# A change to a kernel

A Trainium2 kernel in raw Bass. Each change is traced through the code before it is run; then its result is given, and at the end why.

## The inputs

From the reference program:

~~~python
D_MODEL = 1024
BATCH = 1
SEQ = 1024
DEPTH = 1
DEC_BATCH = 8
DEC_SEQ = 1
PAST_LEN = 2048
PAGE_SIZE = 128
HEAD_DIM = 64
A_HEADS = 8
KV_HEADS = 2
GROUP = A_HEADS // KV_HEADS
CMP_STRIDE = 16
CMP_LEN = 2 * CMP_STRIDE
SEL_BLOCK = 64
N_SELECT = 16
WINDOW = 512
Q_BLOCK = 128
ATTN_SCALE = HEAD_DIM ** -0.5
B_HEADS = 8
B_DK = 128
B_DV = 64
HGRN_CHUNK = 32
D_FF = 4 * D_MODEL
DEEPNORM_ALPHA = (2.0 * DEPTH) ** 0.25
DEEPNORM_BETA = (8.0 * DEPTH) ** -0.25
LN_EPS = 1e-5
NEG = -1e30
FORCE = 1e6
Q_A = A_HEADS * HEAD_DIM
KV_A = 2 * KV_HEADS * HEAD_DIM
GATE_A = 3 * A_HEADS
Q_B = B_HEADS * B_DK
F_B = B_HEADS * B_DK
I_B = B_HEADS * B_DV
G_B = B_HEADS * B_DV
MERGE = 2 * D_MODEL
SPLITS = (Q_A, KV_A, KV_A, KV_A, GATE_A, Q_B, F_B, I_B, G_B, MERGE)
D_IN = Q_A + 3 * KV_A + GATE_A + Q_B + F_B + I_B + G_B + MERGE
kernel_name = 'nsa_hgrn2_deepnorm_hybrid_step'
~~~

The reference program's inputs, by name, type and shape:

~~~text
x_prompt: float32 [1, 1024, 1024]
x_sample: float32 [8, 1, 1024]
cache_cmp_kv: float32 [1, 160, 128, 2, 2, 64]
cache_sel_kv: float32 [1, 160, 128, 2, 2, 64]
cache_win_kv: float32 [1, 8, 512, 2, 2, 64]
state_hgrn: float32 [1, 8, 8, 128, 64]
page_table: int32 [8, 16]
w_in: float32 [1, 1024, 6424]
cmp_w: float32 [1, 2, 32, 64, 64]
cmp_pos: float32 [1, 2, 32, 64]
hgrn_lb_logits: float32 [2, 1024]
hgrn_norm_g: float32 [1, 64]
w_br_a: float32 [1, 512, 1024]
w_br_b: float32 [1, 512, 1024]
w_out: float32 [1, 1024, 1024]
ln1_g: float32 [1, 1024]
ln1_b: float32 [1, 1024]
w_up: float32 [1, 1024, 4096]
w_down: float32 [1, 4096, 1024]
ln2_g: float32 [1, 1024]
ln2_b: float32 [1, 1024]
~~~

## The kernel

This version passes the check below. Parts that the changes do not touch are left out, as marked.

~~~python
from contextlib import ExitStack
import numpy as np
import concourse.bass as bass
from concourse import mybir
F32 = mybir.dt.float32
F32R = mybir.dt.float32r
BF16 = mybir.dt.bfloat16
I32 = mybir.dt.int32
U32 = mybir.dt.uint32
ALU = mybir.AluOpType
ACT = mybir.ActivationFunctionType
AX = mybir.AxisListType
P = 128
D = 1024
KD = D // P
SEQ = 1024
NQ = SEQ // P
NB = 8
T = SEQ + NB
HD = 64
GROUPS = 2
PAGES = 16
PAST = 2048
STRIDE = 16
NCMP_P = SEQ // STRIDE
NCMP_S = PAST // STRIDE
CMP_LEN = 32
WINDOW = 512
SEL_BLOCK = 64
N_SELECT = 16
NBLK_S = PAST // SEL_BLOCK + 1
HG = 8
DV = 64
CH = 32
NCH = SEQ // CH
F_FF = 4096
NEG = -1e30
FORCE = 1e6
LN_EPS = 1e-5
ALPHA = 2.0 ** 0.25
NROW = NB * 8
C_QA, C_GLA, C_QB = 0, 1280, 1304
C_FB, C_IB, C_GB, C_MG = C_QB + 1024, C_QB + 2048, C_QB + 2560, C_QB + 3072
CONSTS = {}
def constants():
    parts = {}
    def put(name, a):
        full = np.zeros((P, int(np.prod(a.shape[1:]))), np.float32)
        full[:a.shape[0]] = a.reshape(a.shape[0], -1)
        parts[name] = full
# ... lines 51 to 73 left out
    at, out = 0, []
# ... lines 75 to 79 left out
def positions():
    end = STRIDE * np.arange(NCMP_P) + CMP_LEN - 1
    return np.concatenate([np.arange(SEQ), end, end]).astype(np.float32)[None, :]
def block_order():
    b = np.arange(NBLK_S)
    return np.ascontiguousarray(np.broadcast_to(b[None, None, :] < b[None, :, None], (16, NBLK_S, NBLK_S)), np.float32)
def decode_biases():
    slope = 2.0 ** -(np.arange(NROW) % 8 + 1.0)
    l, c = np.arange(STRIDE), np.arange(NCMP_S)
    sel = slope[:, None, None] * (STRIDE * c[None, None, :] + l[None, :, None] - PAST)
    wpos = PAST - WINDOW + 4 * np.arange(P)[None, None, :] + np.arange(4)[None, :, None]
    win = np.where(PAST - wpos < WINDOW, slope[:, None, None] * (wpos - PAST), NEG)
    cmp = np.where(c < NCMP_S - 1, slope[:, None] * (STRIDE * c + CMP_LEN - 1 - PAST), NEG)
    zero = np.zeros((NROW, 1))
    return np.concatenate([sel.reshape(NROW, -1), zero, win.reshape(NROW, -1), zero, cmp], axis=1).astype(np.float32)
class Steps:
    def __init__(self, eng, sem):
        self.eng, self.sem, self.n = eng, sem, 0
    def __call__(self, ins):
        ins.then_inc(self.sem, 1)
        self.n += 1
        self.eng.wait_ge(self.sem, self.n)
def hybrid_step(nc, x_p, x_s, c_cmp, c_sel, c_win, state, table, w_in, cmp_w, cmp_pos, lb_logits, norm_g,
                w_br_a, w_br_b, w_out, ln1_g, ln1_b, w_up, w_down, ln2_g, ln2_b, consts, kpos, dbias, before_d,
                y_p, y_s_out, cmp_p, sel_p, win_p, hg_p, cmp_s, sel_s, win_s, hg_s):
    with ExitStack() as ctx:
        def sb(name, shape, dt=F32):
            return ctx.enter_context(nc.sbuf_tensor(name, shape, dt))
        def sem(name):
            return ctx.enter_context(nc.semaphore(name))
        NC_ = consts.shape[1]
        K = sb("consts_sb", [P, NC_])
        def const(name, rows=P):
            at, n = CONSTS[name]
            return K[0:rows, at:at + n]
        ident = const("ident")
        at, n = CONSTS["cmpmask"]
        masks = sb("masks", [P, at + n], BF16)
        def mask(name, i=0, n=P):
            at = CONSTS[name][0] + i * n
            return masks[:, at:at + n]
# ... lines 121 to 124 left out
        WR = 4
        wring_at = (nc.sbuf_base + 31) // 32 * 32
        wring = sb("wring", [P, WR, KD, P])
        ARENA = 32200
        arena_at = (nc.sbuf_base + 31) // 32 * 32
        arena = sb("arena", [P, ARENA])
        PS = ctx.enter_context(nc.psum_tensor("PS", [P, 8, 512], F32))
        def rounded(name, base, at, *dims):
            assert base + 4 * (at + int(np.prod(dims))) <= arena_at + 4 * ARENA
            return nc.alloc_sbuf_tensor_at(name, [P, *dims], F32R, offset=base + 4 * at)
        def view(at, *dims, rows=P):
            n = int(np.prod(dims))
            assert at + n <= ARENA, (at, n)
            v = arena[0:rows, at:at + n]
            names = "abcd"[:len(dims)]
            if len(dims) > 1:
                v = v.rearrange(f"p ({' '.join(names)}) -> p {' '.join(names)}",
                                **{names[i]: dims[i] for i in range(1, len(dims))})
            return v
        o = 0
        gates = view(o, NQ + 1, 24); o += (NQ + 1) * 24
        cw2 = view(o, 2, 8, P); o += 2 * 8 * P
        cpos = view(o, 2, 16); o += 32
        cb = view(o, 2, rows=HD); o += 2
        small = view(o, 64); o += 64
        kvd = view(o, 768, rows=NB); o += 768
        qbd = view(o, NB, NROW); o += NB * NROW
# ... lines 152 to 162 left out
        PT = [view(o, 2, 512)]
# ... lines 164 to 168 left out
        o_q1 = o; o += SEQ
        pr = view(o, 2, SEQ); o += 2 * SEQ
        o_kvtok = o_kept + 10 * T
        xhA = rounded("x_high_att", arena_at, o_kvtok, KD, T)
        xl = rounded("x_low", xT_at, 0, KD, T)
        whA = rounded("w_high_att", arena_at, o_kvtok + KD * T, 2, KD, P)
        wl = rounded("w_low", wring_at, 0, WR, KD, P)
        k1 = rounded("k_high_twice", arena_at, o_k, 2, 2, SEQ)
        k2 = [[rounded(f"k_low{br}{g}", arena_at, o_kept + tile * T, SEQ) for g, tile in enumerate(tiles)]
              for br, tiles in enumerate(((7, 6), (9, 8)))]
        kc1 = rounded("kc_high_twice", arena_at, o_kc, 2, NCMP_P)
        kc2 = rounded("kc_low", arena_at, o, 2, NCMP_P)
        q1 = [rounded("q_high_low0", arena_at, o_q, SEQ), rounded("q_high_low1", arena_at, o_q1, SEQ)]
        q2 = [rounded("q_high0", arena_at, o_q + SEQ, SEQ), rounded("q_high1", arena_at, o_kept + 4 * T, SEQ)]
        ph = sem("phase_done")
        c_in, mk_act = sem("consts_loaded"), sem("masks_ready")
        x_in = [sem(f"x_in{i}") for i in range(3)]
        xt_ps, xt_act, xt_dve = sem("xt_turned"), sem("xt_copied_act"), sem("xt_copied_dve")
        w_in_s = [sem(f"w_loaded{i}") for i in range(WR)]
        u_ps, u_act = sem("unit_chunk_ready"), sem("unit_chunk_copied")
        wh_act, wl_dve = sem("weight_high_parts"), sem("weight_low_parts")
        x_dve, x_pool = sem("x_whole_again_dve"), sem("x_whole_again_pool")
        kt_ps, kt_dve = sem("kv_turned"), sem("kv_copied")
        kv_out, shift_out = sem("kv_stored"), sem("window_shifted")
        cw_in = sem("cmp_weights_loaded")
        cp_ps, cp_act, cp_dve = sem("cmp_parts_ready"), sem("cmp_copied_act"), sem("cmp_steps_dve")
        kc_act, kc_dve = sem("compressed_k_high"), sem("compressed_k_low")
        ka_act, ka_dve, ka_pool, pos_in = sem("k_high_staged"), sem("k_low_staged"), sem("positions_staged"), sem("positions_loaded")
        q_s, ss_ps, e_act, m_dve, p_dve, q_row = (sem("q_staged"), sem("scores_ready"), sem("exp_done"), sem("max_done"),
                                      sem("probs_scaled"), sem("slope_row_set"))
        dch = sem("dve_steps")
        t_ps, t_act, t_dve, pv_ps, o_act = (sem("probs_turned"), sem("probs_copied_act"), sem("probs_copied_dve"),
                                            sem("pv_groups_done"), sem("attn_out_copied"))
        def toks(t):
            return P if t < NQ else NB
        wv = w_in[0].rearrange("(k p) c -> p k c", p=P)
        wv = (wv[:, 0:4], wv[:, 4:8])
        units = [(wv, C_QA + P * i, P, hA[:, i, :], ACT.Copy) for i in range(10)]
        units += [(wv, C_GLA, 24, hG, ACT.Sigmoid)]
        NU_ATT = len(units)
        CHUNKS = [(T // 3 * i, T // 3) for i in range(3)]
        def unit_out(x, m, cn):
            return PS[0:m, x % 5, 0:cn]
        NJ = 16 * NQ
        NOUT = 4 * NQ
        def job(j):
            pair, i, wc, two = j // 32, j // 4 % NQ, j // 2 % 2, j % 2
            return 2 * pair + two, i, wc
        def blocks(j):
            h, i, wc = job(j)
            if not wc:
                return [(0, P * b, P, P * b) for b in range(i + 1)]
            lo = max(0, i - 4)
            return [(1, P * b, P, P * (b - lo)) for b in range(lo, i + 1)] + [(2, 0, NCMP_P, 640)]
        def groups(j):
            bl = blocks(j)
            return [bl[:4]] + ([bl[4:]] if len(bl) > 4 else [])
        first_group = [0]
        second_groups = [0]
        for j in range(NJ):
            first_group.append(first_group[-1] + len(groups(j)))
            second_groups.append(second_groups[-1] + len(groups(j)) - 1)
        def evacuations(gr):
            full = sum(n == P for _, _, n, _ in gr)
            return [(P, 0, P * full)] * (full > 0) + [(NCMP_P, P * full, P * (full + 1))] * (full < len(gr))
        def exps(j):
            return 6 * (j // 4) + (1, 2, 4, 6)[j % 4]
        NSEL, NWIN = PAST + 1, WINDOW + 1
# ... lines 237 to 264 left out
        before = view(o, NBLK_S, NBLK_S, rows=16)
# ... lines 266 to 270 left out
        def xt_of(n, c, par, g):
            return xt2[HD * par:HD * (par + 1), n % 2, 1024 * c:1024 * (c + 1)].rearrange(
                "p (q g n) -> p q g n", q=4, g=2)[:, :, g, :]
# ... lines 274 to 311 left out
        U_IB, U_H = NU_ATT, NU_ATT + 8
# ... lines 313 to 322 left out
        BY_ACT = (0, 1, 4, 5, 6, 7)
        def wstep(h, s):
            return 20 * (h // 2) + 9 * (h % 2) + s
        wsteps = [(h, s) for h in range(HG) for s in range(11 if h % 2 else 9)]
        for i, (h, s) in enumerate(wsteps):
            assert wstep(h, s) == i
        def copied(i):
            mine = wsteps[i][1] in BY_ACT
            return (w_act if mine else w_dve), sum((s in BY_ACT) == mine for _, s in wsteps[:i + 1])
        xr = view(0, 2, D)
        mT = view(4 * T, KD, T)
# ... lines 334 to 356 left out
        NG = F_FF // (2 * P)
        U_M = len(units)
# ... lines 359 to 362 left out
        U_U = len(units)
# ... lines 364 to 367 left out
        NM = 3 * KD
# ... lines 369 to 382 left out
        def unit_done(n):
            if n < U_M:
                return u_ps, 3 * (n + 1)
            if n < U_U:
                i, part = (n - U_M) // 3, (n - U_M) % 3
                return g_ps, 4 * (3 * i + 2) + (1, 2, 4)[part]
            return u_ps, 3 * (n + 1 - (U_U - U_M))
        SPLITS_M, SPLITS_U = NU_ATT, NU_ATT + 2 * KD
        block = ctx.enter_context(nc.Block())
        @block.sync
        def _(sp):
            def load_unit(n):
                v, c, m, _, _ = units[n]
                if n >= WR:
                    sp.wait_ge(*unit_done(n - WR))
                for half in range(2):
                    sp.dma_start(wring[:, n % WR, 4 * half:4 * half + 4, 0:m], v[half][:, :, c:c + m]
                                 ).then_inc(w_in_s[n % WR], 16)
            sp.dma_start(K[:, :], consts).then_inc(c_in, 16)
            sp.dma_start(posrow, kpos).then_inc(pos_in, 16)
            for t in range(NQ + 1):
                if t >= 3:
                    sp.wait_ge(xt_ps, 2 * (t - 2))
                src = x_p[0, P * t:P * (t + 1), :] if t < NQ else x_s[:, 0, :]
                sp.dma_start(xs[0:toks(t), t % 3, :], src).then_inc(x_in[t % 3], 16)
                if t < WR:
# ... lines 409 to 446 left out
            for b in range(NB):
                n = 32 + b
                if b < 2:
                    sp.wait_ge(v_s, 15 + b)
                    sp.wait_ge(d_ps, 2 * 16 * 2 + 2 * (15 + b))
                else:
                    sp.wait_ge(d_ps, 96 + b - 1)
                sp.dma_start(raw[:, b % 2, 0:1024].rearrange("p (l c) -> p l c", l=4),
# ... lines 455 to 489 left out
            for t in range(NQ + 1):
                if t >= 2:
                    sp.wait_ge(f_dve, t - 1)
                src = x_p[0, P * t:P * (t + 1), :] if t < NQ else x_s[:, 0, :]
                sp.dma_start(xr[0:toks(t), t % 2, :], src).then_inc(xr_in[t % 2], 16)
            for g in range(NG):
# ... lines 496 to 508 left out
            for t in range(NQ + 1):
                sp.wait_ge(y_s, t + 1)
                dst = y_p[0, P * t:P * (t + 1), :] if t < NQ else y_s_out[:, 0, :]
                sp.dma_start(dst, x1[0:toks(t), t, :]).then_inc(y_out, 16)
            sp.wait_ge(y_out, 16 * (NQ + 1))
        def split_product(pe, out, wh, wlow, xh, xlow):
            tiles = len(wh)
            for k in range(tiles):
                for i, (w, x) in enumerate(((wh[k], xh[k]), (wh[k], xlow[k]), (wlow[k], xh[k]))):
                    mm = pe.matmul(out, w, x, start=(k == 0 and i == 0), stop=(k == tiles - 1 and i == 2))
            return mm
        def split_high(act, n, dst):
            m = units[n][2]
            act.wait_ge(w_in_s[n % WR], 32 * (n // WR + 1))
            act.activation(dst[:, :, 0:m], wring[:, n % WR, :, 0:m], ACT.Copy).then_inc(wh_act, 1)
        def split_low(dve, n, q, high):
            m = units[n][2]
            dve.wait_ge(wh_act, q + 1)
            dve.tensor_tensor(wl[:, n % WR, :, 0:m], wring[:, n % WR, :, 0:m], high[:, :, 0:m].bitcast(F32), ALU.subtract
                              ).then_inc(wl_dve, 1)
        def unit_matmuls(pe, n):
            v, c, m, _, _ = units[n]
            pe.wait_ge(w_in_s[n % WR], 32 * (n // WR + 1))
            for ci, (c0, cn) in enumerate(CHUNKS):
# ... lines 533 to 535 left out
                if n < NU_ATT:
                    mm = split_product(pe, unit_out(x, m, cn), [whA[:, n % 2, k, 0:m] for k in range(KD)],
                                       [wl[:, n % WR, k, 0:m] for k in range(KD)],
                                       [xhA[:, k, c0:c0 + cn] for k in range(KD)],
                                       [xl[:, k, c0:c0 + cn] for k in range(KD)])
                else:
                    for k in range(KD):
                        mm = pe.matmul(unit_out(x, m, cn), wring[:, n % WR, k, 0:m], xT[:, k, c0:c0 + cn],
# ... lines 544 to 546 left out
        def _(pe):
# ... lines 548 to 593 left out
            def scores(j):
                h, i, wc = job(j)
                if j % 16 == 0:
                    pe.wait_ge(q_s, 4 * (j // 16 + 1))
                    pe.wait_ge(q_row, 4 * (j // 16 + 1))
                if j % 64 == 0:
                    pe.wait_ge(ka_act, 2 * (h // 4 + 1))
                    pe.wait_ge(ka_dve, 4 * (h // 4 + 1))
                    pe.wait_ge(ka_pool, (2, 5)[h // 4])
                if j == 0:
                    pe.wait_ge(mk_act, 1)
                if j == 2:
                    pe.wait_ge(kc_act, 1)
                    pe.wait_ge(kc_dve, 2)
                    pe.wait_ge(ka_pool, 3)
                if j >= 2:
                    pe.wait_ge(e_act, exps(j - 2))
                qa, qb = q1[h % 2][:, P * i:P * (i + 1)], q2[h % 2][0:65, P * i:P * (i + 1)]
                g = h // 4
                if not wc:
                    spans = [(0, g, k0, min(512, P * (i + 1) - k0), k0) for k0 in range(0, P * (i + 1), 512)]
                else:
                    lo, n = P * max(0, i - 4), P * min(i + 1, 5)
                    spans = [(1, g, lo + k0, min(512, n - k0), k0) for k0 in range(0, n, 512)]
                n = spans[-1][3] + spans[-1][4]
                adds = [(n - P, mask("causal"))] + ([(0, mask("winlow"))] if wc and i >= 4 else [])
                for br, g, k0, n, col in spans:
                    out = PS[:, 2 * (j % 2) + col // 512, col % 512:col % 512 + n]
                    pe.matmul(out, qa, k1[:, br, g, k0:k0 + n], start=True, stop=False)
                    mine = [(c, m) for c, m in adds if col <= c < col + n]
                    mm = pe.matmul(out, qb, k2[br][g][0:65, k0:k0 + n], start=False, stop=True)
                    for c, m in mine:
                        mm = pe.matmul(PS[:, 2 * (j % 2) + c // 512, c % 512:c % 512 + P], mask("ident"), m, start=False,
                                       stop=True, skip_group_check=True)
                if wc:
                    pe.matmul(PS[:, 2 * (j % 2) + 1, 128:128 + NCMP_P], qa, kc1[:, g, :], start=True, stop=False)
                    mm = pe.matmul(PS[:, 2 * (j % 2) + 1, 128:128 + NCMP_P], qb, kc2[0:65, g, :], start=False, stop=True)
                    mm = pe.matmul(PS[:, 2 * (j % 2) + 1, 128:128 + NCMP_P], mask("ident"), mask("cmpmask", i, NCMP_P), start=False, stop=True,
                                   skip_group_check=True)
                mm.then_inc(ss_ps, 1)
            def turn(j, gi):
                h, i, wc = job(j)
                if gi == 0:
                    pe.wait_ge(p_dve, j + 1)
                    if j >= 1:
                        pe.wait_ge(t_act, j)
                else:
                    if second_groups[j] >= 1:
                        pe.wait_ge(t_dve, second_groups[j])
                for b, (br, k0, n, col) in enumerate(groups(j)[gi]):
                    mm = pe.transpose(PS[0:n, 4 + gi, P * b:P * (b + 1)], pr[:, j % 2, col:col + n], ident)
                mm.then_inc(t_ps, 1)
            def pv(n):
                h, i, wc = job(2 * n)
                g, j1 = h // 4, 2 * n + 1
                pe.wait_ge(t_act, j1 + 1)
                pe.wait_ge(t_dve, second_groups[j1 + 1])
                if wc == 0 and n >= 4:
                    pe.wait_ge(o_act, n // 2 - 1)
                bl = blocks(2 * n)
                for b, (br, k0, r, col) in enumerate(bl):
                    if br == 2:
                        v = vcN[:, g, :]
                    else:
                        at = 384 + 256 * br + HD * g
                        v = kvtok[:, k0 // P, at:at + HD]
                    for two in range(2):
                        mm = pe.matmul(PS[HD * two:HD * (two + 1), 6 + i % 2, 0:P], v[0:r, :],
                                       PT[(2 * n + two) % 3][0:r, b // 4, P * (b % 4):P * (b % 4 + 1)],
                                       start=(wc == 0 and b == 0), stop=(wc == 1 and b == len(bl) - 1),
                                       skip_group_check=True)
                mm.then_inc(pv_ps, 1)
            scores(0)
            scores(1)
            for j in range(NJ + 1):
                if j + 2 < NJ:
                    scores(j + 2)
                if j < NJ:
                    for gi in range(len(groups(j))):
                        turn(j, gi)
# ... lines 674 to 678 left out
            pe.matmul(PS[:, 7, 0:NB], const("pagespread", PAGES), tabf, start=True, stop=True).then_inc(pe_r, 1)
            pe.matmul(PS[0:NROW, 6, 0:24], const("ownT", NB), gates[0:NB, NQ, :], start=True, stop=True).then_inc(pe_r, 1)
            def cmp_turn(n):
                pe.wait_ge(raw_in[n % 2], 16 * (n // 2 + 1))
                for a, (c, par, q) in enumerate((c, par, q) for c in range(2) for par in range(2) for q in range(4)):
                    if a % 4 == 0 and n >= 1:
                        pe.wait_ge((cx_act, cx_dve)[c], 4 * (n - 1) + 2 * (par + 1))
                    at = 256 * (2 * q + par) + P * c
                    mm = pe.transpose(PS[:, a // 4, P * (a % 4):P * (a % 4 + 1)], raw[:, n % 2, at:at + P], ident)
                    if a % 4 == 3:
                        mm.then_inc(d_ps, 1)
            def cmp_products(n):
                b, half = n // 2, n % 2
                pe.wait_ge(cx_act, 4 * (n + 1))
                pe.wait_ge(cx_dve, 4 * (n + 1))
                if half == 0 and b >= 2:
                    pe.wait_ge(vc_s, b - 1)
                for c in range(2):
                    for q in range(4):
                        mm = pe.matmul(PS[:, 4 + 2 * (b % 2) + c, 0:256], cw2[:, c, 4 * half + q, :],
                                       xt2[:, n % 2, 256 * (4 * c + q):256 * (4 * c + q + 1)],
                                       start=(half == 0 and q == 0), stop=(half == 1 and q == 3))
                mm.then_inc(dc_ps, 1)
# ... lines 702 to 721 left out
            def sel_turn(n):
                m = n - 16
                pe.wait_ge(raw_in[n % 2], 16 * (n // 2 + 1))
                for a in range(8):
                    if a % 4 == 0:
                        if m >= 1:
                            pe.wait_ge((d_act, d_dve)[a // 4], m)
                    mm = pe.transpose(PS[:, 4 + a // 4, P * (a % 4):P * (a % 4 + 1)],
                                      raw[:, n % 2, 256 * a:256 * a + P], ident)
                    if a % 4 == 3:
                        mm.then_inc(d_ps, 1)
            def sel_scores(m):
                b, half = m // 2, m % 2
                for s in range(2):
                    pe.wait_ge((d_act, d_dve)[s], m + 1)
                    pe.matmul(PS[0:NROW, 2 * half + s, :], qbd[:, b, :], ktd[:, s, :], start=(b == 0),
                              stop=(b == NB - 1)).then_inc(sc_ps, 1)
# ... lines 739 to 803 left out
            def wbank(h, s):
                i = wstep(h, s)
                if i >= 3:
                    pe.wait_ge(*copied(i - 3))
                return 5 + i % 3
            def turn_out(h):
                pe.wait_ge(on_s, h + 1)
                for s in (9, 10):
                    bank = wbank(h, s)
                    for j in range(4):
                        mm = pe.transpose(PS[:, bank, P * j:P * (j + 1)], onb[:, 4 * (s - 9) + j, :], ident)
                    mm.then_inc(w_ps, 1)
# ... lines 816 to 901 left out
            def turn_x1(t):
                n = toks(t)
                pe.wait_ge(x1_s, t + 1)
                for half in range(2):
                    if t >= 2:
                        pe.wait_ge(x1l_dve, 2 * (t - 2) + half + 1)
                    for j in range(4):
                        k = 4 * half + j
                        mm = pe.transpose(PS[:, 4 + 2 * (t % 2) + half, P * j:P * j + n], x1[0:n, t, P * k:P * (k + 1)],
                                          ident[0:n, 0:n])
                    mm.then_inc(xt1_ps, 1)
# ... lines 913 to 928 left out
            def up(i):
                n = U_U + i
                pe.wait_ge(wl_dve, SPLITS_U + i + 1)
                for ci, (c0, cn) in enumerate(CHUNKS):
                    x = 3 * i + ci
                    if x >= 5:
                        pe.wait_ge(relu_act, x - 4)
                    split_product(pe, unit_out(x, P, cn), [whM[:, i % 2, k] for k in range(KD)],
                                  [wl[:, n % WR, k] for k in range(KD)], [x1h[:, k, c0:c0 + cn] for k in range(KD)],
                                  [xl[:, k, c0:c0 + cn] for k in range(KD)]).then_inc(u_ps, 1)
# ... lines 939 to 958 left out
        def _(act):
# ... lines 960 to 970 left out
            def unit_copy(n):
                v, c, m, dst, fn = units[n]
                for ci, (c0, cn) in enumerate(CHUNKS):
                    act.wait_ge(u_ps, 3 * n + ci + 1)
                    act.activation(dst[0:m, c0:c0 + cn], unit_out(3 * n + ci, m, cn), fn).then_inc(u_act, 1)
# ... lines 976 to 980 left out
            def stage_q(n):
                cols = slice(512 * (n % 2), 512 * (n % 2 + 1))
                if n >= 2:
                    act.wait_ge(ss_ps, 16 * (n - 1))
                for two in range(2):
                    q = hA[HD * two:HD * (two + 1), n // 2, cols]
                    act.activation(q1[two][HD * two:HD * (two + 1), cols], q, ACT.Copy, scale=HD ** -0.5).then_inc(q_s, 1)
                    act.activation(q2[two][0:HD, cols], q, ACT.Copy, scale=HD ** -0.5).then_inc(q_s, 1)
            def stage_k(g):
                for br in range(2):
                    act.activation(k1[0:HD, br, g, :], hA[HD * g:HD * (g + 1), 6 + 2 * br, 0:SEQ], ACT.Copy
                                   ).then_inc(ka_act, 1)
            act.wait_ge(kt_ps, 2 * (NQ + 1))
            stage_k(0)
# ... lines 995 to 1001 left out
            def exp(j):
                h, i, wc = job(j)
                sc = PS[:, 2 * (j % 2):2 * (j % 2) + 2, :].rearrange("p a n -> p (a n)")
                act.wait_ge(m_dve, j + 1)
                if j >= 2:
                    act.wait_ge(t_ps, first_group[j - 1])
                if not wc:
                    n = P * (i + 1)
                    act.activation(pr[:, j % 2, 0:n], sc[:, 0:n], ACT.Exp,
                                   bias=small[:, 16 * (j % 4):16 * (j % 4) + 1],
                                   accum_out=small[:, 16 * (j % 4) + 4:16 * (j % 4) + 5]).then_inc(e_act, 1)
                else:
                    for w, (c0, n) in enumerate(((0, P * min(i + 1, 5)), (640, NCMP_P))):
                        act.activation(pr[:, j % 2, c0:c0 + n], sc[:, c0:c0 + n], ACT.Exp, bias=small[:, 16 * (j % 4) + w:16 * (j % 4) + w + 1],
                                       accum_out=small[:, 16 * (j % 4) + 4 + w:16 * (j % 4) + 5 + w]).then_inc(e_act, 1)
            def out(n):
                pair, i = n // NQ, n % NQ
                act.wait_ge(pv_ps, 2 * n + 2)
                act.activation(aT[:, pair, P * i:P * (i + 1)], PS[:, 6 + i % 2, 0:P], ACT.Copy).then_inc(o_act, 1)
# ... lines 1021 to 1026 left out
            for j in range(NJ):
# ... lines 1028 to 1031 left out
                for e, (r, c0, c1) in enumerate(ev):
                    ins = act.activation(PT[j % 3][0:r, 0, c0:c1], PS[0:r, 4, c0:c1], ACT.Copy)
                    if e == len(ev) - 1:
                        ins.then_inc(t_act, 1)
                if j + 2 < NJ:
                    exp(j + 2)
                if j % 4 == 2 and j >= 6:
# ... lines 1039 to 1046 left out
            def part1(b):
                act.wait_ge(dc_ps, 2 * b + 2)
                if b >= 1:
                    act.wait_ge(kv_d, b)
                act.activation(tmp1, PS[HD:P, 4 + 2 * (b % 2):6 + 2 * (b % 2), 0:256].rearrange(
                    "p c (g n) -> p c g n", g=2), ACT.Copy).then_inc(kv_a, 1)
# ... lines 1053 to 1076 left out
            for b in range(NB):
                act.wait_ge(d_ps, 96 + b + 1)
                act.wait_ge(sc_ps, (31, 32)[b] if b < 2 else 33 + b - 1)
                act.activation(ktd[:, b % 2, :], PS[:, 4 + b % 2, :], ACT.Copy).then_inc(d_act, 1)
            act.wait_ge(dve_r, 7)
# ... lines 1082 to 1094 left out
            def step_copy(h, s):
                i = wstep(h, s)
                act.wait_ge(w_ps, i + 1)
                dst = kkt[:, 4 * s:4 * s + 4, :] if s < 2 else Ub[:, 8 * (s - 4):8 * (s - 3), :]
                if s == 0 and h >= 1:
                    act.wait_ge(w_ps, wstep(h - 1, 7) + 1)
                if s == 4:
                    act.wait_ge(vt_ps, NQ + 1)
                    if h >= 1:
                        act.wait_ge(s_s, NCH * h)
                act.activation(dst, PS[:, 5 + i % 3, :].rearrange("p (a n) -> p a n", n=dst.shape[2]), ACT.Copy
                               ).then_inc(w_act, 1)
            ra = Steps(act, r_act)
            def decay(h):
                act.wait_ge(hf, h + 1)
                if h >= 1:
                    act.wait_ge(hk, h)
                act.activation(lfb, fT[:, h % 2, 0:SEQ], ACT.Ln).then_inc(hl, 1)
                act.wait_ge(hs, h + 1)
                act.activation(lfb, lcb, ACT.Exp, scale=-1.0).then_inc(he, 1)
                act.wait_ge(he, 2 * h + 1)
                act.activation(lcb, lcb, ACT.Exp).then_inc(he, 1)
# ... lines 1117 to 1157 left out
            def rstd_of(t):
                n = toks(t)
                act.wait_ge(ln_v, t + 1)
                ra2(act.activation(rstd[0:n, 0:1], mv[0:n, 1:2], ACT.Ln, bias=epsb[0:n, :]))
                ra2(act.activation(rstd[0:n, 1:2], rstd[0:n, 0:1], ACT.Exp, scale=-0.5))
# ... lines 1163 to 1199 left out
        def _(dve):
# ... lines 1201 to 1216 left out
            for t in range(NQ + 1):
                n = toks(t)
                dve.wait_ge(kt_ps, 2 * t + 1)
                kv = kvtok[:, t, :] if t < NQ else kvd
                dve.tensor_copy(kv[0:n, 0:512], PS[0:n, 4 + 2 * (t % 2), :]).then_inc(kt_dve, 1)
                dve.wait_ge(kt_ps, 2 * t + 2)
                dve.tensor_copy(kv[0:n, 512:768], PS[0:n, 5 + 2 * (t % 2), 0:256]).then_inc(kt_dve, 1)
                dve.tensor_copy(gates[0:n, t, :], PS[0:n, 5 + 2 * (t % 2), 256:280]).then_inc(kt_dve, 1)
            def low_k(g):
                for br in range(2):
                    k = hA[HD * g:HD * (g + 1), 6 + 2 * br, 0:SEQ]
                    dve.tensor_copy(k1[HD:P, br, g, :], k).then_inc(ka_dve, 1)
                    dve.wait_ge(ka_act, 2 * g + br + 1)
                    dve.wait_ge(ka_dve, 4 * g + 2 * br + 1)
                    dve.tensor_tensor(k2[br][g][0:HD, :], k, k1[HD * g:HD * (g + 1), br, g, :].bitcast(F32), ALU.subtract
                                      ).then_inc(ka_dve, 1)
            def slope_row(n):
                cols = slice(512 * (n % 2), 512 * (n % 2 + 1))
                if n >= 2:
                    dve.wait_ge(ss_ps, 16 * (n - 1))
                for two in range(2):
                    dve.tensor_scalar(q2[two][64:65, cols], const("fresh")[64:65, cols], 0.0, 2.0 ** -(2 * (n // 2) + two + 1),
                                      ALU.mult, ALU.add).then_inc(q_row, 1)
                    dve.wait_ge(q_s, 4 * n + 2 * two + 1)
                    at, to = slice(HD * two, HD * (two + 1)), slice(HD * (1 - two), HD * (2 - two))
                    dve.scalar_tensor_tensor(out=q1[two][to, cols], in0=hA[at, n // 2, cols], scalar=HD ** -0.5,
                                             in1=q1[two][at, cols].bitcast(F32), op0=ALU.mult, op1=ALU.subtract
                                             ).then_inc(q_row, 1)
            dve.wait_ge(kt_ps, 2 * (NQ + 1))
            low_k(0)
# ... lines 1247 to 1263 left out
            slope_row(0)
            slope_row(1)
            steps = Steps(dve, dch)
            def mark(ins):
                ins.then_inc(dch, 1)
                steps.n += 1
            def maxima(j):
                h, i, wc = job(j)
                dve.wait_ge(ss_ps, j + 1)
                sc = PS[:, 2 * (j % 2):2 * (j % 2) + 2, :].rearrange("p a n -> p (a n)")
                nm = small[:, 16 * (j % 4):16 * (j % 4) + 4]
                n = P * (i + 1) if not wc else P * min(i + 1, 5)
                if wc:
                    ins = dve.tensor_reduce(nm[:, 1:2], sc[:, 640:704], AX.X, ALU.max, negate=True)
                    if i == 0:
                        steps(ins)
                        steps(dve.tensor_scalar(nm[:, 1:2], nm[:, 1:2], 1e29, None, ALU.min))
                    else:
                        mark(ins)
                dve.tensor_reduce(nm[:, 0:1], sc[:, 0:n], AX.X, ALU.max, negate=True).then_inc(m_dve, 1)
            def scale(j):
                h, i, wc = job(j)
                dve.wait_ge(e_act, exps(j))
                sm = small[:, 16 * (j % 4):16 * (j % 4) + 16]
                w = 2 if wc else 1
                if wc and i == 0:
                    steps(dve.tensor_scalar(sm[:, 5:6], sm[:, 5:6], 1e-30, None, ALU.max))
                steps(dve.reciprocal(sm[:, 8:8 + w], sm[:, 4:4 + w]))
                gt = gates[:, i, 3 * h:3 * h + 3]
                if wc:
                    mark(dve.tensor_scalar(pr[:, j % 2, 640:704], pr[:, j % 2, 640:704], sm[:, 9:10], gt[:, 0:1], ALU.mult, ALU.mult))
                n = P * (i + 1) if not wc else P * min(i + 1, 5)
                dve.tensor_scalar(pr[:, j % 2, 0:n], pr[:, j % 2, 0:n], sm[:, 8:9], gt[:, 1 + wc:2 + wc], ALU.mult, ALU.mult
                                  ).then_inc(p_dve, 1)
            def second(j):
                if len(groups(j)) < 2:
                    return
                dve.wait_ge(t_ps, first_group[j] + 2)
                if j >= 3:
                    dve.wait_ge(pv_ps, (j - 3) // 2 + 1)
                ev = evacuations(groups(j)[1])
                for e, (r, c0, c1) in enumerate(ev):
                    ins = dve.tensor_copy(PT[j % 3][0:r, 1, c0:c1], PS[0:r, 5, c0:c1])
                    if e == len(ev) - 1:
                        ins.then_inc(t_dve, 1)
            maxima(0)
            maxima(1)
            scale(0)
            for j in range(NJ):
                if j + 2 < NJ:
                    maxima(j + 2)
                if j + 1 < NJ:
                    scale(j + 1)
                second(j)
                if j == 2:
                    low_k(1)
                if j % 16 == 4 and 1 <= j // 16 < 7:
                    slope_row(j // 16 + 1)
            ds = Steps(dve, dst2)
            ds(dve.memset(qbd[:, :, :], 0.0))
            qf = qbd.rearrange("p b r -> p (b r)")
# ... lines 1325 to 1346 left out
            def blocks_of(b):
                dve.wait_ge(kv_a, b + 1)
                if b >= 2:
                    dve.wait_ge(vc_ps, b - 1)
                for c in range(2):
                    for g in range(2):
                        dst = kcd[:, b, :] if c == 0 else vct[:, b % 2, :]
                        ins = dve.scalar_tensor_tensor(
                            out=dst[HD * g:HD * (g + 1), 0:NCMP_S - 1],
                            in0=PS[0:HD, 4 + 2 * (b % 2) + c, NCMP_S * g:NCMP_S * (g + 1) - 1],
                            scalar=cb[0:HD, c:c + 1], in1=tmp1[:, c, g, 1:NCMP_S], op0=ALU.add, op1=ALU.add)
                ins.then_inc(kv_d, 1)
            def cmp_v(b):
                dve.wait_ge(vc_ps, b + 1)
                dve.tensor_copy(vcd[:, b, :], PS[:, 4 + 2 * (b % 2), 256:384]).then_inc(vc_s, 1)
# ... lines 1362 to 1380 left out
            ds(dve.tensor_scalar(dsm[:, 6:7], dsm[:, 3:4], 1e-30, None, ALU.max))
            ds(dve.reciprocal(dsm[:, 7:8], dsm[:, 6:7]))
            rs(dve.tensor_scalar(P_cmp, P_cmp, dsm[:, 7:8], None, ALU.mult))
            dve.wait_ge(pe_r, 4)
# ... lines 1385 to 1416 left out
            dve.wait_ge(act_r, 3)
            ds(dve.reciprocal(dsm[:, 8:10], dsm[:, 4:6]))
            ds(dve.tensor_tensor(dsm[:, 10:12], dsm[:, 8:10], grow[:, 1:3], ALU.mult))
            ds(dve.tensor_scalar(P_sel, P_sel, dsm[:, 10:11], None, ALU.mult))
# ... lines 1421 to 1448 left out
            hv(dve.tensor_tensor(lbt[:, 5, :], lbt[:, 3, :], lbt[:, 4, :], ALU.add))
            hv(dve.reciprocal(lbt[:, 2, :], lbt[:, 5, :]))
            hv(dve.tensor_tensor(lbt[:, 0, :], lbt[:, 3, :], lbt[:, 2, :], ALU.mult))
            hv(dve.tensor_scalar(lbt[:, 1, :], lbt[:, 0, :], -1.0, 1.0, ALU.mult, ALU.add))
# ... lines 1453 to 1455 left out
            for t in range(NQ + 1):
                n = toks(t)
                dve.wait_ge(vt_ps, t + 1)
                dve.tensor_copy(vt[:, t, :] if t < NQ else vdec, PS[0:n, 5 + t % 3, :]).then_inc(vt_dve, 1)
            maskb = const("hgmask").bitcast(U32)
            def turned_out(h):
                for s in (9, 10):
                    i = wstep(h, s)
                    dve.wait_ge(w_ps, i + 1)
                    c0 = 512 * (s - 9)
                    dve.scalar_tensor_tensor(out=rT[:, h // 2, c0:c0 + 512], in0=PS[:, 5 + i % 3, :], scalar=ngt[:, 0:1],
                                             in1=gbs[:, h // 2, c0:c0 + 512], op0=ALU.mult, op1=ALU.mult
                                             ).then_inc(w_dve, 1)
# ... lines 1469 to 1491 left out
            for h in range(HG):
# ... lines 1493 to 1500 left out
                for c in range(NCH):
# ... lines 1502 to 1505 left out
                    if c == 0:
                        ins = dve.tensor_copy(Sb[:, 0, :], Ub[:, 0, :])
                    else:
                        ins = dve.scalar_tensor_tensor(out=Sb[:, c, :], in0=Sb[:, c - 1, :], scalar=dec[:, c:c + 1],
                                                       in1=Ub[:, c, :], op0=ALU.mult, op1=ALU.add)
# ... lines 1511 to 1554 left out
            def x_low(k):
                dve.wait_ge(xh_act, k + 1)
                dve.tensor_tensor(xl[:, k, :], xT[:, k, :], xhM[:, k, :].bitcast(F32), ALU.subtract).then_inc(xl_dve, 1)
# ... lines 1558 to 1576 left out
            def norm(t, done):
                n = toks(t)
                y = x1[0:n, t, :]
                lc(dve.bn_stats(stats[0:n, 0, :], y[:, 0:512]))
                lc(dve.bn_stats(stats[0:n, 1, :], y[:, 512:D]))
                dve.bn_aggr(mv[0:n, :], stats[0:n, :, :]).then_inc(ln_v, 1)
                dve.wait_ge(ln_r, 2 * (t + 1))
                lc(dve.tensor_scalar(y, y, mv[0:n, 0:1], rstd[0:n, 1:2], ALU.subtract, ALU.mult))
                lc(dve.tensor_tensor(y, y, lng[0:n, 0, :], ALU.mult))
                dve.tensor_tensor(y, y, lng[0:n, 1, :], ALU.add).then_inc(done, 1)
            def x1_low(t):
                for half in range(2):
                    dve.wait_ge(xt1_act, 2 * t + half + 1)
                    at = (slice(None), slice(4 * half, 4 * half + 4), slice(P * t, P * t + toks(t)))
                    dve.tensor_tensor(xl[at], PS[:, 4 + 2 * (t % 2) + half, :].rearrange("p (j n) -> p j n", j=4)[:, :, 0:toks(t)],
                                      x1h[at].bitcast(F32), ALU.subtract).then_inc(x1l_dve, 1)
# ... lines 1593 to 1613 left out
            def square(i):
                u = uT[(i // 2) % 2][:, i % 2, 0, :]
                dve.wait_ge(relu_act, 3 * (i + 1))
                dve.tensor_tensor(u, u, u, ALU.mult).then_inc(sq_dve, 1)
            def hidden_low(i):
                g = i // 2
                dve.wait_ge(uh_act, i + 1)
                dve.tensor_tensor(uR[g % 2][:, i % 2, 0, :], uT[g % 2][:, i % 2, 0, :],
                                  uR[g % 2][:, i % 2, 1, :].bitcast(F32), ALU.subtract).then_inc(ul_dve, 1)
            def weights_low(i):
                if i < F_FF // P:
                    split_low(dve, U_U + i, SPLITS_U + i, whM[:, i % 2])
            def moments(t):
                n = toks(t)
                for half in range(2):
                    lc(dve.bn_stats(stats2[0:n, t, half, :], x1[0:n, t, 512 * half:512 * (half + 1)]))
                lc(dve.bn_aggr(mv2[0:n, t, 0:2], stats2[0:n, t, :, :]))
                dve.tensor_scalar(mv2[0:n, t, 2:3], mv2[0:n, t, 0:1], -1.0, None, ALU.mult).then_inc(l2_v, 1)
            def shift(t):
                dve.wait_ge(l2_g, t + 1)
                y = x1[0:toks(t), t, :]
                dve.tensor_tensor(y, y, lng[0:toks(t), 1, :], ALU.add).then_inc(y_s, 1)
            for g in range(NG + 1):
# ... lines 1637 to 1641 left out
                if g == 0:
                    hidden_low(1)
                    weights_low(3)
                else:
                    for t in range(NQ + 1):
                        if g < NG and t == 1:
# ... lines 1648 to 1653 left out
                            dve.wait_ge(dn_ps, d + 1)
                            if g > 1:
                                dve.wait_ge(dn_dve, d - 17)
                            y = x1[0:n, t, 512 * half:512 * (half + 1)]
                            dve.tensor_tensor(y, y, PS[0:n, 5 + d % 3, :], ALU.add).then_inc(dn_dve, 1)
                        if g == NG:
                            dve.wait_ge(dn_dve, d + 1)
                            moments(t)
                            if t >= 2:
                                shift(t - 2)
                if g < NG:
                    dve.wait_ge(wdh_act, g + 1)
                    dve.tensor_tensor(wdl[:, g % 2], wdn[:, g % 2], wdh[:, :, :].bitcast(F32), ALU.subtract
                                      ).then_inc(wdl_dve, 1)
            shift(NQ - 1)
            shift(NQ)
        @block.gpsimd
        def _(pool):
            pool.wait_ge(u_ps, 3 * NU_ATT)
            pool.wait_ge(xt_dve, 2 * (NQ + 1))
            for k in range(5, KD):
                pool.tensor_tensor(xT[:, k, :], xl[:, k, :].bitcast(F32), xhA[:, k, :].bitcast(F32), ALU.add).then_inc(x_pool, 1)
            pool.wait_ge(pos_in, 16)
            pool.wait_ge(kt_ps, 2 * (NQ + 1))
            for br in range(2):
                pool.tensor_copy(k2[br][0][64:65, :], posrow[:, 0:SEQ]).then_inc(ka_pool, 1)
            pool.tensor_copy(kc2[64:65, :, :], posrow[:, SEQ:].rearrange("a (g n) -> a g n", g=2)).then_inc(ka_pool, 1)
            pool.wait_ge(ka_act, 4)
            pool.wait_ge(ka_dve, 8)
            pool.wait_ge(ka_pool, 2)
            for br in range(2):
                pool.tensor_copy(k2[br][1][64:65, :], k2[br][0][64:65, :].bitcast(F32)).then_inc(ka_pool, 1)
            pool.wait_ge(ix_s, 2)
            for n in range(32):
                src = (c_cmp if n < 16 else c_sel)[0].rearrange("n (r l) c g d -> (n r) (l c g d)", l=8)
                b, half = (n % 16) // 2, n % 2
                if n >= 2:
                    pool.wait_ge(d_ps, 4 * (n - 1) if n <= 17 else 64 + 2 * (n - 17))
                if n >= 18:
                    pool.wait_ge(v_s, n - 17)
                pool.indirect_dma_start(out=raw[:, n % 2, :], out_offset=None, in_=src,
                                        in_offset=bass.IndirectOffsetOnAxis(ap=idx[:, half, b:b + 1], axis=0)
                                        ).then_inc(raw_in[n % 2], 16)
            pool.wait_ge(ph, 6)
            pool.memset(vbd, 0.0).then_inc(zd, 1)
            pool.wait_ge(zd, 1)
            pool.wait_ge(vt_dve, NQ + 1)
            for h in range(HG + 1):
                if h < HG:
                    if h >= 1:
                        pool.wait_ge(w_ps, wstep(h - 1, 7) + 1)
                    for j in range(4):
                        pool.tensor_copy(vbd[CH * j:CH * (j + 1), :, j, :],
                                         vt[CH * j:CH * (j + 1), :, DV * h:DV * (h + 1)]).then_inc(vb_s, 1)
                if h >= 1:
                    pool.wait_ge(s_s, NCH * h)
                    pool.dma_start(hg_p[0, 0, h - 1], Sb[:, NCH - 1, :]).then_inc(hg_out, 16)
            pool.wait_ge(ln2_in, 32)
            for t in range(NQ + 1):
                pool.wait_ge(l2_n, t + 1)
                y = x1[0:toks(t), t, :]
                pool.tensor_tensor(y, y, lng[0:toks(t), 0, :], ALU.mult).then_inc(l2_g, 1)
_INS = ['x_prompt', 'x_sample', 'cache_cmp_kv', 'cache_sel_kv', 'cache_win_kv', 'state_hgrn', 'page_table', 'w_in',
        'cmp_w', 'cmp_pos', 'hgrn_lb_logits', 'hgrn_norm_g', 'w_br_a', 'w_br_b', 'w_out', 'ln1_g', 'ln1_b', 'w_up',
        'w_down', 'ln2_g', 'ln2_b']
_KV = (2, GROUPS, HD)
_OUTS = [(1, SEQ, D), (NB, 1, D), (1, 1, SEQ) + _KV, (1, 1, SEQ) + _KV, (1, 1, WINDOW) + _KV, (1, 1, HG, P, DV),
         (1, NB, 1) + _KV, (1, NB, 1) + _KV, (1, NB, WINDOW) + _KV, (1, NB, HG, P, DV)]
def kernel(**inputs):
# ... lines 1723 to 1729 left out
    for name, a in given.items():
        arrays[f"in_{name}"] = a
        args.append(nc.dram_tensor(f"in_{name}", a.shape, mybir.dt.from_np(a.dtype), kind="ExternalInput").ap())
    for i, shape in enumerate(_OUTS):
        args.append(nc.dram_tensor(f"out_{i}", shape, F32, kind="ExternalOutput").ap())
# ... lines 1735 to 1738 left out
~~~

## The check

Each version is built for the chip and then run in the instruction-level simulator with its race detector on. The run must end, and the outputs must be finite and agree with the reference within bounds. A version can fail by a data race, a semaphore race, a deadlock, NaN or inf, wrong values, a read of memory that it has not written, or a refusal by the build. The simulator fills memory that was never written with NaN and refuses most reads of bytes that still belong to an earlier tile.

## Change 1, to the kernel above

~~~diff
--- before.py
+++ after.py
@@ -194,9 +194,10 @@
         cp_ps, cp_act, cp_dve = sem("cmp_parts_ready"), sem("cmp_copied_act"), sem("cmp_steps_dve")
         kc_act, kc_dve = sem("compressed_k_high"), sem("compressed_k_low")
         ka_act, ka_dve, ka_pool, pos_in = sem("k_high_staged"), sem("k_low_staged"), sem("positions_staged"), sem("positions_loaded")
-        q_s, ss_ps, e_act, m_dve, p_dve, q_row = (sem("q_staged"), sem("scores_ready"), sem("exp_done"), sem("max_done"),
+        q_s, ss_ps, e_act, m_dve, p_pool, q_row = (sem("q_staged"), sem("scores_ready"), sem("exp_done"), sem("max_done"),
                                       sem("probs_scaled"), sem("slope_row_set"))
-        dch = sem("dve_steps")
+        dch, rc_dve = sem("dve_steps"), sem("row_sums_inverted")
+        pc_pool = sem("cmp_probs_scaled")
         t_ps, t_act, t_dve, pv_ps, o_act = (sem("probs_turned"), sem("probs_copied_act"), sem("probs_copied_dve"),
                                             sem("pv_groups_done"), sem("attn_out_copied"))
         def toks(t):
@@ -634,7 +635,9 @@
             def turn(j, gi):
                 h, i, wc = job(j)
                 if gi == 0:
-                    pe.wait_ge(p_dve, j + 1)
+                    pe.wait_ge(p_pool, j + 1)
+                    if wc:
+                        pe.wait_ge(pc_pool, j // 4 * 2 + j % 2 + 1)
                     if j >= 1:
                         pe.wait_ge(t_act, j)
                 else:
@@ -1288,13 +1291,7 @@
                 w = 2 if wc else 1
                 if wc and i == 0:
                     steps(dve.tensor_scalar(sm[:, 5:6], sm[:, 5:6], 1e-30, None, ALU.max))
-                steps(dve.reciprocal(sm[:, 8:8 + w], sm[:, 4:4 + w]))
-                gt = gates[:, i, 3 * h:3 * h + 3]
-                if wc:
-                    mark(dve.tensor_scalar(pr[:, j % 2, 640:704], pr[:, j % 2, 640:704], sm[:, 9:10], gt[:, 0:1], ALU.mult, ALU.mult))
-                n = P * (i + 1) if not wc else P * min(i + 1, 5)
-                dve.tensor_scalar(pr[:, j % 2, 0:n], pr[:, j % 2, 0:n], sm[:, 8:9], gt[:, 1 + wc:2 + wc], ALU.mult, ALU.mult
-                                  ).then_inc(p_dve, 1)
+                dve.reciprocal(sm[:, 8:8 + w], sm[:, 4:4 + w]).then_inc(rc_dve, 1)
             def second(j):
                 if len(groups(j)) < 2:
                     return
@@ -1678,11 +1675,26 @@
             for br in range(2):
                 pool.tensor_copy(k2[br][0][64:65, :], posrow[:, 0:SEQ]).then_inc(ka_pool, 1)
             pool.tensor_copy(kc2[64:65, :, :], posrow[:, SEQ:].rearrange("a (g n) -> a g n", g=2)).then_inc(ka_pool, 1)
-            pool.wait_ge(ka_act, 4)
-            pool.wait_ge(ka_dve, 8)
-            pool.wait_ge(ka_pool, 2)
-            for br in range(2):
-                pool.tensor_copy(k2[br][1][64:65, :], k2[br][0][64:65, :].bitcast(F32)).then_inc(ka_pool, 1)
+            for j in range(NJ):
+                h, i, wc = job(j)
+                sm = small[:, 16 * (j % 4):16 * (j % 4) + 16]
+                gt = gates[:, i, 3 * h:3 * h + 3]
+                pool.wait_ge(rc_dve, j + 1)
+                if j == 0:
+                    pool.wait_ge(ka_pool, 3)
+                if wc:
+                    pool.tensor_scalar(pr[:, j % 2, 640:704], pr[:, j % 2, 640:704], sm[:, 9:10], gt[:, 0:1], ALU.mult, ALU.mult
+                                       ).then_inc(pc_pool, 1)
+                n = P * (i + 1) if not wc else P * min(i + 1, 5)
+                pool.tensor_scalar(pr[:, j % 2, 0:n], pr[:, j % 2, 0:n], sm[:, 8:9], gt[:, 1 + wc:2 + wc], ALU.mult, ALU.mult
+                                   ).then_inc(p_pool, 1)
+                if j == 8:
+                    pool.wait_ge(ka_act, 4)
+                    pool.wait_ge(ka_dve, 8)
+                    pool.wait_ge(p_pool, 9)
+                    for br in range(2):
+                        pool.tensor_copy(k2[br][1][64:65, :], k2[br][0][64:65, :].bitcast(F32)).then_inc(ka_pool, 1)
+                    pool.wait_ge(ka_pool, 5)
             pool.wait_ge(ix_s, 2)
             for n in range(32):
                 src = (c_cmp if n < 16 else c_sel)[0].rearrange("n (r l) c g d -> (n r) (l c g d)", l=8)
~~~

### Trace

1. The diff, hunk by hunk.
- Semaphores: `p_dve` becomes `p_pool`. `rc_dve` and `pc_pool` are new.
- `turn(j, 0)` on PE waits `p_pool` at j+1, and for wc also `pc_pool` at `j // 4 * 2 + j % 2 + 1`.
- DVE `scale(j)`: the reciprocal increments `rc_dve` and is no longer waited on. The two multiplications of `pr` are gone.
- Pool: a loop over 128 jobs does those multiplications, touching `pr[:, j % 2]`, `small` slot j%4 and `gates`. The row-64 copies into `k2[br][1]` move to after job 8, with `p_pool` and `ka_pool` waits around them.

2. Are the counts right? wc jobs have j%4 in {2, 3}. For j=2 the wait is 0+0+1=1, for j=3 it is 2, for j=6 it is 3, and for j=127 it is 62+1+1=64. Pool increments `pc_pool` twice per four jobs, 64 in all. `p_pool` and `rc_dve` each rise once per job, to 128. `scale` is called for 0 and then for j+1 up to 127, which gives 128 increments of `rc_dve`. The counts agree.

3. Can a later Pool increment stand in for an earlier one? The Trainium skill's GPSIMD page says each Q7 core starts N+1 only after finishing its share of N, and an instruction completes when all eight cores have. So N cannot complete after N+1, and `p_pool` at j+1 means job j is finished. The cmp product has its own `pc_pool`, waited on by PE, so nothing is inferred across the two.

4. Does Pool read finished data? `exp(j)` writes `pr[:, j % 2]` and sums at sm[4:6]. DVE waits `e_act` at `exps(j)`: 1 for j=0, 2 for j=1, 4 for j=2, 6 for j=3. Then comes the reciprocal with `rc_dve`, then Pool's `pool.wait_ge(rc_dve, j + 1)`. The increment hangs on the engine instruction that writes sm[8:8+w], so both the reciprocal and, through DVE's wait, the exponentials are visible. For wc the width is w=2, so sm[9] exists. For non-wc only sm[8] is read. The columns, 0:n with n at most 640 and 640:704, are those the exps wrote; for non-wc, 0:128(i+1) matches too.

5. Does Pool have the gates? DVE copies them from PSUM in the `kt_ps` loop, each with `kt_dve`, long before `scale(0)`. Pool does not wait on `kt_dve`. DVE is a strict FIFO, and between the copies and reciprocal(0) lie `low_k(0)`'s wait on its own copy via `ka_dve`, the maxima and the `e_act` wait. The completed reciprocal comes after those copies, so `rc_dve` at 1 covers them. The gate index `3 * h + 1 + wc` is at most 23 of 24.

6. Is `pr[:, j % 2]` overwritten early? `exp(j+2)` waits `t_ps` at `first_group[j + 1]`, which is every group of turn(j). turn(j) started only after `p_pool` j+1 and, for wc, `pc_pool`. For j=2: `exp(4)` waits for turn(2), which waited `p_pool` 3 and `pc_pool` 1. Closed by those two waits in `turn`. The second group follows the first on PE's queue.

7. Is slot j%4 of `small` reused early? DVE no longer waits for its reciprocal, and Pool reads sm[8:10] later. `scale(j+4)` waits for `exp(j+4)`, which waited for turn(j+2), which waited `p_pool` j+3. Pool's job j is then done, and so is reciprocal(j), whose sums `exp(j+4)` overwrites. For j=0: `scale(4)` needs turn(2), so `p_pool` is at least 3. `maxima(j+4)` writes columns 0:2 only, which Pool never touches.

8. Does the removal of `steps` and `mark` unbalance `dch`? Both count `steps.n` with each increment, and the remaining calls do so too. For wc with i=0, the clamp of sm[5] is still waited on through `steps` before the reciprocal reads it, which closes the same-engine hazard the Trainium skill's VectorE page warns of.

9. Do the two Pool products collide, or cross cores? Columns 0:640 and 640:704 are disjoint. Each works within its own partitions, and job j+1 uses the other half of `pr`. Job j+2's data cannot appear before turn(j).

10. The moved copies. `k2[0][1]` sits on tile 6 and `k2[1][1]` on tile 8; the layout of `hA` is left out, but those are the k tiles that `low_k(1)` reads on partitions 64 to 127. Pool waits `ka_act` 4 and `ka_dve` 8 before writing row 64, the same guards as before. The source row `k2[br][0][64:65]` is covered by `ka_pool` 3 waited on at job 0, and the copy stays on partition 64, one core. PE first needs these rows at j=64, with `ka_pool` 5. The count is 3+2=5.

11. Can Pool hang at job 8? It needs `rc_dve` 9, so DVE is in its iteration j=7 and has passed `low_k(1)` at j=2. That issues ka_dve 5 to 8 and itself waits `ka_act` 3 and 4. `p_pool` 9 is Pool's own ninth increment. DVE's stall in `low_k(1)` comes after scale(3), so Pool can serve jobs 0 to 3 meanwhile, as DVE did. The place of `stage_k(1)` on ACT is left out, but what it can depend on is no later than before. PE's turn(0) waits for Pool, which waits only for reciprocal(0) and its own `ka_pool` 3. No cycle.

12. After the loop. Pool's gathers start at `ix_s` 2, whose increments are left out; nothing printed in attention waits for a gather. Later DVE writes that may reuse `pr` follow `second(127)`. Job 127 is wc with i=7 and has two groups, so it waits for the last turn, and thus for Pool's last jobs.

13. Is the new instruction legal on Pool? `pr`, `small` and `gates` are arena views in SBUF, so the PSUM ban is not met. Both pointer scalars are fp32 [128, 1]. The Trainium skill does not say that GpSimd lacks `tensor_scalar`. The shared port with DVE costs time only. Two semaphores are added; the full total is partly left out, but the growth is small.

14. No fault was found. The riskiest new access is Pool's in-place scaling of `pr[:, j % 2, 640:704]` against PE's transposes, closed by `pe.wait_ge(pc_pool, j // 4 * 2 + j % 2 + 1)`. The residual doubt is in left-out lines and builder rules. The forecast is a pass.

Verdict before the run: it passes the check (chance of passing: 87 in 100).

### Result

The version passed the check. It also gave the right result on a Trainium2 chip.

## Why change 1 passed

A near version failed with a data race:

~~~text
RaceCondition: Serialization hazard (Pool instruction with Q7 core 0 reading SBUF partitions 64-79 then Pool instruction with Q7 core 4 reading SBUF partitions 64-79): the earlier instruction is Pool instruction #11 and engine Pool is only synchronized with Pool instructions through #10 when the current instruction issues; two Q7 cores both reading, or both writing, the same 16 SBUF partitions at the same time can corrupt data and hang the Pool engine (seen on trn2 hardware). Make the Pool engine wait for the earlier instruction's completion before it issues the current one.
Earlier instruction:
[cut]
~~~

From that version to this one:

~~~diff
--- before.py
+++ after.py
@@ -1681,4 +1681,6 @@
                 gt = gates[:, i, 3 * h:3 * h + 3]
                 pool.wait_ge(rc_dve, j + 1)
+                if j == 0:
+                    pool.wait_ge(ka_pool, 3)
                 if wc:
                     pool.tensor_scalar(pr[:, j % 2, 640:704], pr[:, j % 2, 640:704], sm[:, 9:10], gt[:, 0:1], ALU.mult, ALU.mult
@@ -1690,7 +1692,8 @@
                     pool.wait_ge(ka_act, 4)
                     pool.wait_ge(ka_dve, 8)
-                    pool.wait_ge(ka_pool, 2)
+                    pool.wait_ge(p_pool, 9)
                     for br in range(2):
                         pool.tensor_copy(k2[br][1][64:65, :], k2[br][0][64:65, :].bitcast(F32)).then_inc(ka_pool, 1)
+                    pool.wait_ge(ka_pool, 5)
             pool.wait_ge(ix_s, 2)
             for n in range(32):
~~~

The easiest break is on Pool itself. Its Q7 cores are counted from the operand's start partition (a settled fact behind the message). The copies into `k2[br][0][64:65]` and `kc2[64:65]` therefore use core 0 on partitions 64-79, while the 128-row `pool.tensor_scalar` on `pr` uses core 4 there. The rule comes from the message: two cores reading, or both writing, the same 16 partitions must be separated by a wait for completion. The GPSIMD page adds that consecutive Pool instructions are no barrier between cores.

The near version had no `pool.wait_ge(ka_pool, 3)` at j == 0. `rc_dve` at 1 covers only two of the three position copies, because `scores(0)` on PE waits for `ka_pool` at 2 and waits for 3 only at j == 2. Its message, core 0 then core 4 with Pool synchronized only through #10, likely names the third copy (`kc2`) and job 0's product. The added wait covers all three copies.

The reverse change comes at j == 8. `pool.wait_ge(p_pool, 9)` makes products 0 to 8 complete before the core 0 copies, and `pool.wait_ge(ka_pool, 5)` completes those two copies before job 9. The near run stopped earlier, so what these two prevent was not run separately. The handoffs hold too: `rc_dve` j+1 precedes Pool's reads, and `p_pool` with `pc_pool` precedes PE's transposes. The chip run was also right.

The trace in hindsight. The forecast was right, but the closest risk was not closed. Steps 4, 6 and 7 soundly settle the handoff of `pr` and `small` between engines. Step 9 asks about cores only for the two products, and step 10 notes "one core" without seeing that it is core 0 on partitions that core 4 serves in the products. Steps 10 and 11 use the `ka_pool` and `p_pool` waits for data and deadlock only, and step 14 ranks Pool's scaling of `pr` against PE's transposes as riskiest. Step 10 leaned on the left-out layout of `hA`, step 11 on the left-out place of `stage_k(1)`, and step 13 on silence about `tensor_scalar` on GpSimd. The pass settles the doubts on build and hang.

To carry over. When work moves to Pool, compare the start partitions of neighbouring Pool instructions: where a copy starting at partition 64 meets a 128-partition operation, look for a wait on the earlier one's completion in both directions, even if the data are unrelated.
